# A change to a kernel

A Trainium2 kernel in raw Bass. Each change is traced through the code before it is run; then its result is given, and at the end why.

## The inputs

From the reference program:

~~~python
D_MODEL = 2048
BATCH = 1
SEQ = 256
DEPTH = 2
HEAD_DIM = 128
MIX_WIDTH = 2048
Q_BLOCK = 128
ROPE_THETA = 10000.0
EPS = 1e-6
MASKED = -1e30
FORCED = 1e9
NSA_HEADS = 8
NSA_KV_GROUPS = 2
NSA_CMP_LEN = 32
NSA_CMP_STRIDE = 16
NSA_CMP_HIDDEN = 256
NSA_SEL_LEN = 64
NSA_SEL_TOPN = 16
NSA_WINDOW = 512
DIFF_HEADS = 4
DIFF_QK_DIM = 64
DIFF_V_DIM = 128
DSA_HEADS = 12
DSA_KV_HEADS = 4
IDX_HEADS = 16
IDX_DIM = 64
DSA_TOPK_MAX = 256
MEM_HEADS = 4
MEM_LEN = 256
EVEN_SPLITS = (
    NSA_HEADS * HEAD_DIM,
    6 * NSA_KV_GROUPS * HEAD_DIM,
    NSA_HEADS * 3,
    NSA_HEADS * HEAD_DIM,
    DIFF_HEADS * 2 * DIFF_QK_DIM,
    DIFF_HEADS * 2 * DIFF_QK_DIM,
    DIFF_HEADS * DIFF_V_DIM,
    DIFF_HEADS * DIFF_V_DIM,
    MEM_HEADS * HEAD_DIM,
    MEM_HEADS * HEAD_DIM,
)
EVEN_IN = sum(EVEN_SPLITS)
ODD_IN = sum(ODD_SPLITS)
DEPTH_2 = 1
POOL_WIDTH = 1024
POOL_WINDOWS = (2, 4, 8, 16)
POOL_GROUPS = len(POOL_WINDOWS)
POOL_GROUP = POOL_WIDTH // POOL_GROUPS
def setup_inputs(seed=0):
    out = dict(first_inputs(seed))
    for name, value in second_inputs(seed + 1).items():
        if name != "x":
            out[name + "_2"] = value
    return out
def setup_inputs(seed=0):
    import zlib
    import numpy as np
    out = dict(_drawn_inputs(seed))
    spreads = {}
    factors = {'norm_gain': 3.049,
     'mem_norm_gain': 8.0,
     'mem_qk_gain': 8.0,
     'nsa_qk_gain': 8.0,
     'diff_qk_gain': 5.539,
     'diff_lambda': 7.103,
     'diff_subln_gain': 6.381,
     'dsa_qk_gain': 8.0,
     'g_mix_2': 4.806,
     'g_cross_2': 8.0,
     'g_mem_2': 8.0,
     'g_ffn_2': 64.0,
     'g_final_2': 7.839}
    for name, (base, spread) in spreads.items():
        noise = np.random.default_rng([zlib.crc32(name.encode()), seed]).standard_normal(out[name].shape)
        drawn = base * np.exp(spread * noise) if base else spread * noise
        out[name] = __import__('jax').numpy.asarray(drawn.astype(out[name].dtype))
    for name, factor in factors.items():
        out[name] = (out[name] * factor).astype(out[name].dtype)
    return out
~~~

## The kernel

This version passes the check below. Parts that the changes do not touch are left out, as marked.

~~~python
import math
from contextlib import ExitStack
import concourse.bass as bass
from concourse import mybir
import numpy as np
F32 = mybir.dt.float32
F32R = mybir.dt.float32r
BF16 = mybir.dt.bfloat16
I32 = mybir.dt.int32
U32 = mybir.dt.uint32
ALU = mybir.AluOpType
ACT = mybir.ActivationFunctionType
AX = mybir.AxisListType.X
P = 128
D = 2048
S = 256
# ... lines 17 to 29 left out
SG = 64
SD = S - SG
EA_KV, EA_G, EA_Z, EB, EM, EVEN_IN = 1024, 2560, 2584, 3608, 5656, 6680
OI, OZ, OM, ODD_IN = 2560, 3664, 5200, 6224
def tables():
# ... lines 35 to 69 left out
    pairs = np.zeros((P, 2, P), f)
    for i in range(P):
        pairs[i, 0, i % SG] = 1.0
        pairs[i, 1, SG + i % SG] = 1.0
    out["pairs"] = pairs
# ... lines 75 to 84 left out
def build_in(nc, A, out, ctx):
    def sb(name, shape, dt=F32):
        return ctx.enter_context(nc.sbuf_tensor(name, shape, dt))
    def sem(name):
        return ctx.enter_context(nc.semaphore(name))
    ps = ctx.enter_context(nc.psum_tensor("ps", [P, 8, 512], F32))
# ... lines 91 to 109 left out
    def W(off, *shape):
        n = int(np.prod(shape))
        assert off + n <= WORK, (off, shape)
        v = work[:, off:off + n]
        if len(shape) == 2:
            v = v.rearrange("p (a b) -> p a b", a=shape[0])
        elif len(shape) == 3:
            v = v.rearrange("p (a b c) -> p a b c", a=shape[0], b=shape[1])
        return v
# ... lines 119 to 125 left out
    norm_var = sem("norm_var")
    norm_sd = sem("norm_sd")
    norm_r = sem("norm_r")
    over = sem("over")
    both = sem("both")
    handed = sem("handed")
    vbd_in = sem("vbd_in")
    blk_hi = sem("blk_hi")
    blk_lo = sem("blk_lo")
    act_step = sem("act_step")
    dve_step = sem("dve_step")
    sq_ready = sem("sq_ready")
    sq_free = sem("sq_free")
    turn_ready = sem("turn_ready")
    turn_act = sem("turn_act")
    turn_dve = sem("turn_dve")
    s_ready = sem("s_ready")
    m_ready = sem("m_ready")
    p_ready = sem("p_ready")
    a_ready = sem("a_ready")
    t_ready = sem("t_ready")
    pt_ready = sem("pt_ready")
    o_ready = sem("o_ready")
    o_used = sem("o_used")
    rel_ready = sem("rel_ready")
    relu_done = sem("relu_done")
    rel_used = sem("rel_used")
    const_in = sem("const_in")
    mem_in = sem("mem_in")
    mem_half = sem("mem_half")
    late_in = sem("late_in")
    bank_done = sem("bank_done")
    quarter_sq = sem("quarter_sq")
    rows_act = sem("rows_act")
    rows_dve = sem("rows_dve")
# ... lines 161 to 166 stand in the diff
    h_in = sem("h_in")
    y_set = sem("y_set")
    picked = sem("picked")
    landed_e = [sem(f"landed_e{b}") for b in range(5)]
    paired = sem("paired")
    pick_in = sem("pick_in")
    row_in = [sem(f"row_in{b}") for b in range(3)]
    row_used = sem("row_used")
    x_away = sem("x_away")
    x_back = sem("x_back")
    row_gelu = sem("row_gelu")
    row_c = sem("row_c")
    joined = sem("joined")
    half_hi = sem("half_hi")
    half_lo = sem("half_lo")
    ident_in = sem("ident_in")
    gated = sem("gated")
    fin_g = sem("fin_g")
    fin_mul = sem("fin_mul")
    fin_r = sem("fin_r")
    x_in = sem("x_in")
    fin_in = sem("fin_in")
    fin_sum = sem("fin_sum")
    fin_var = sem("fin_var")
    fin_sd = sem("fin_sd")
    dve_out = sem("dve_out")
    mix_hi = sem("mix_hi")
    mix_ready = sem("mix_ready")
    mix_lo = sem("mix_lo")
    gelu_done = sem("gelu_done")
    sums_done = sem("sums_done")
    cmp_ready = sem("cmp_ready")
    comp_mm = sem("comp_mm")
    comp_soft = sem("comp_soft")
    comp_exp = sem("comp_exp")
# ... lines 202 to 236 left out
    class OutGemm:
        def __init__(self, w, parts, columns):
            self.first, self.parts = len(items) // 4, parts
            self.act0, self.dve0 = evacs[-1]
            self.steps = [[(j, c, j == part[0], j == part[-1]) for c in cols for j in part]
                          for part, cols in zip(parts, columns)]
# ... lines 243 to 246 left out
        def part(self, p):
# ... lines 248 to 267 left out
    def part(name, k):
# ... lines 269 to 272 left out
    g_memkv[0] = Gemm(part("mem_w_kv", 0), 0, 1024, ("split2", MKV, MV[0]))
    g_memkv[1] = Gemm(part("mem_w_kv", 1), 0, 1024, ("split2", MKV1, MV1))
    g_m[0] = Gemm(part("even_w", EM), 0, EVEN_IN - EM, M_PROJ)
    g_akv = Gemm(part("even_w", EA_KV), 0, EA_G - EA_KV, A_PROJ[:, :, EA_KV:EA_G])
    g_b = Gemm(part("even_w", EB), 0, EM - EB, B_PROJ)
    g_aq = Gemm(part("even_w", 0), 0, EA_KV, A_PROJ[:, :, 0:EA_KV])
# ... lines 279 to 284 left out
    g_gz = Gemm(part("even_w", EA_G), 0, EB - EA_G, A_PROJ[:, :, EA_G:EB], STEP_GZ)
    g_out[0] = OutGemm(part("w_out", 0), ((2, 3), (0, 1)), ((0, 1, 2, 3), (2, 3, 0, 1)))
    g_m[1] = Gemm(part("odd_w", OM), 0, ODD_IN - OM, M_PROJ, order=(2, 3, 0, 1))
    g_ci = Gemm(part("odd_w", OI), 0, OZ - OI, C_PROJ[:, :, OI:OZ], STEP_CI)
    g_c = Gemm(part("odd_w", 0), 0, OI, C_PROJ)
    g_cz = Gemm(part("odd_w", OZ), 0, OM - OZ, C_PROJ[:, :, OZ:OM])
    g_out[1] = OutGemm(part("w_out", 1), ((3,), (0, 1, 2)), ((0, 1, 2, 3), (3, 0, 1, 2)))
    D_PROJ = W(4096, NT, 4096)
    g_in2 = Gemm(part("w_in_2", 0), 0, 4096, D_PROJ, order=(3, 0, 1, 2))
    g_out2 = OutGemm(part("w_out_2", 0), ((0, 1), (2, 3)), ((0, 1, 2, 3), (0, 1, 2, 3)))
# ... lines 295 to 299 left out
    g_xk = Gemm(part("w_ck_2", 0), 0, 512, XKV[:, :, 0:512], rows=mT)
    g_xq = Gemm(part("w_cq_2", 0), 0, 512, XQ, norm=14)
    g_xv = Gemm(part("w_cv_2", 0), 0, 512, XKV[:, :, 512:1024], rows=mT)
# ... lines 303 to 314 left out
    QTR = 32
    PARTS = E1 // QTR
    order = [("U", 0), ("U", 1)]
    for q in range(PARTS):
        order.append(("V", q))
        if q + 2 < PARTS:
            order.append(("U", q + 2))
    u_first = [n_static + QTR * order.index(("U", q)) for q in range(PARTS)]
    v_first = [n_static + QTR * order.index(("V", q)) for q in range(PARTS)]
    LASTU = PARTS - 2
    END_BANKS = (4, 5, 6, 7, 0, 1, 2, 3)
    c_first = [QTR * q for q in range(PARTS)]
# ... lines 327 to 468 left out
    plan["xk"] = head_turn(heads_of(XKV, 0, 4), XKT)
    plan["xq"] = head_turn(heads_of(XQ, 0, 4), XQT, DH ** -0.5)
    cross_units = plain_units(
        4, lambda h: XQT[:, h], lambda h: XKT[:, h],
        lambda h: (lambda c_: XKV[:, c_, 512 + h * DH:512 + (h + 1) * DH]),
        lambda t, h: Y[:, t, h * DH:(h + 2) * DH])
    plan["ax"] = Attention([cross_units[u] for u in (0, 2, 1, 3)])
    PX, PXT = W(SCR, 4, 2, S), W(20784, 4, 4 * P)
    plan["y3"] = row_turn(Y, None, (0,))
    plan["x4"] = row_turn(Y, G_FFN)
    SQUARES = 192
    TG = 8
    STEPS = S // TG
    STEPS = SD // TG
    CTS = [W(QTR * SD * q, QTR, SD) for q in range(2)]
    E1T = W(20064, S)
    E2T = W(20320, S)
    GT = W(20576, S)
    def WB(off, *shape):
        return W(off, int(np.prod(shape)) // 2).bitcast(BF16)
    TP = TG // 2
    hot_r = WB(12288, 2, TP, P, 2).rearrange("p (b u r j) -> p b u r j", b=2, u=TP, j=2)
    hot_e = WB(13312, 2, TP, E1, 2).rearrange("p (b u e j) -> p b u e j", b=2, u=TP, j=2)
    hot_g = WB(14336, 2, TP, 3, E1, 2).rearrange("p (b u n e j) -> p b u n e j", b=2, u=TP, n=3, j=2)
    GATES = WB(17408, SD // 2, 3, 2).rearrange("p (u n j) -> p u n j", n=3, j=2)
    E1B, E2B = [WB(17696 + 96 * k, SD // 2, 2).rearrange("p (u j) -> p u j", j=2) for k in range(2)]
    IOTA_B = WB(17888, P, 2).rearrange("p (r j) -> p r j", j=2)
    REST = W(18016, 2, SD)
    KEPT = PARTS - 1
    PIECES = 8
    STAGE = W(18528, 2, KEPT * QTR * TG)
    GBUF = W(12288, STEPS, QTR, TG)
    gates_kept = nc.dram_tensor("gates_kept", (P, KEPT, STEPS, QTR * TG), F32, kind="Internal").ap()
    ROWS = [W(22912, D), W(18432, D), x[:, 1]]
    HROW, GROW = W(20864, D), W(22912, D)
# ... lines 504 to 510 stand in the diff
    V16 = W(12288, NT, 16, 16)
    RANKS = W(12800, 3, 256)
    CAND = W(13312, 8, 64)
    LIMIT = W(13568, 256)
    ROW_OF = WB(13824, 16, 16).rearrange("p (a k) -> p a k", a=16)
    I16B = WB(13952, NT, 2, 8, 16, 2).rearrange("p (t j x r) -> p t j x r", t=NT, j=2, r=2)
    RANKB = WB(14464, 2, NT, 8, 16).rearrange("p (j t h k) -> p j t h k", j=2, t=NT, h=8)
    SC16 = W(15360, NT, 8, 16)
    OTHER = 18432
    PICK = WB(8192, 8, 256).rearrange("p (h x) -> p h x", h=8)
    KEYS = W(16128, NT, 3, P)
    SKN = W(16896, 2, P)
    MXK = W(16896, NT, 8)
    I16U = W(17152, NT * 16, 16).bitcast(U32)
    CI16U = W(17664, 3, NT * 8, 16).bitcast(U32)
    plan["sk"] = Turn([([SKN[:, j] for j in range(2)], [(SKT, (0, P), (0, 2 * P), None)])])
    plan["keys"] = Turn([([KEYS[:, t, 0] for t in range(NT)] + [KEYS[:, t, 1] for t in range(NT)],
                          [(W(20064, 2 * S), (0, P), (0, 2 * S), None)]),
                         ([KEYS[:, t, 2] for t in range(NT)], [(GT, (0, P), (0, S), None)])])
    mk_kept = nc.dram_tensor("mk_kept", (P, 4, S), F32, kind="Internal").ap()
    mv_kept = nc.dram_tensor("mv_kept", (P, NT, 512), F32, kind="Internal").ap()
    raw_e = nc.alloc_sbuf_tensor_at("raw_e", [P, 5, 2048], F32, offset=RAW_AT)
    lo_e = nc.alloc_sbuf_tensor_at("lo_e", [P, 5, 2048], F32R, offset=RAW_AT)
    hi_e = nc.alloc_sbuf_tensor_at("hi_e", [P, 3, 2048], F32R, offset=RAW_AT + 4 * 5 * 2048)
    gsm = sb("gsm", [P, 4, P])
    c_more = nc.alloc_sbuf_tensor_at("c_more", [P, 2 * S], F32R, offset=RAW_AT + 4 * (2 * RAW * 2048 + 4 * S + WORK + P + P // 2))
    c_hole = nc.alloc_sbuf_tensor_at("c_hole", [P, 2 * SD], F32R, offset=RAW_AT + 4 * (2 * RAW * 2048 + 4 * S + 20480))
    C = [c_parts[:, 0], c_parts[:, 1], c_more, c_hole]
    IOTA = gsm[:, 3]
    PICKS, PICK_OF, AROW, CROW = gsm[:, 0, 0:SG], gsm[:, 0, SG:P], gsm[:, 1, 0:SG], gsm[:, 1, SG:P]
    LAM = W(11264, 4, 64)
    GFIN = W(16384, D)
    XG, XG1 = W(4096, 1024), W(8192, D)
    posi = sb("posi", [P, NT], I32)
    inv2 = sb("inv2", [P, 16])
    block = ctx.enter_context(nc.Block())
    @block.sync
    def _(sp):
        for t in range(NT):
            sp.dma_start(Y[:, t, 0:D // 2], A["mem"][t * P:(t + 1) * P, 0:D // 2]).then_inc(mem_half, 16)
        for n in range(n_static):
            it = items[n]
            if n == 1:
                for t in range(NT):
                    sp.dma_start(Y[:, t, D // 2:D], A["mem"][t * P:(t + 1) * P, D // 2:D]).then_inc(mem_in, 16)
            if n >= RAW:
                sp.wait_ge(item_used, n - RAW + 1)
            dst = raw[:, n % RAW, 0:it.size]
            sp.dma_start(dst, it.src).then_inc(landed[n % RAW], 16)
            if n == RAW - 1:
                for t in range(NT):
                    sp.dma_start(x[:, t], A["x"][0, t * P:(t + 1) * P]).then_inc(x_in, 16)
        uu = A["w_u_t"]
        vv = A["w_v_2"][0].rearrange("(r c) d -> c r d", c=E1)
        for n, (what, q) in enumerate(order):
            of = uu if what == "U" else vv
            for m in range(QTR):
# ... lines 568 to 573 stand in the diff
    AT_MK_ROOTS, AT_MK_HEADS, AT_MK_TURN = 2, 3, 5
    AT_MEM_ROOTS, AT_MEM_HEADS, AT_MEM_TURN, AT_MEM = 2, 3, 4, 6
    AT_RAW, AT_K, AT_K_ROOTS, AT_K_HEADS = 13, 17, 19, 20
    AT_B_SQUARES, AT_B_ROOTS, AT_B_HEADS, AT_B_TURN, AT_B, AT_BLK = 24, 26, 27, 31, 35, 36
    AT_AQ, AT_AQ_ROOTS, AT_AQ_HEADS = 40, 42, 43
    AT_CH, AT_SUB, AT_SUB_ROOTS, AT_SUB_HEADS, AT_KCN, AT_ROWS = 47, 48, 49, 50, 49, 52
    AT_CMP, AT_CMP_ROOTS, AT_CMP_HEADS, AT_KCT, AT_GATES, AT_QK = 51, 52, 53, 56, 58, 57
    AT_DQ_TURN, AT_DK_TURN, AT_MIX, AT_DILATED = 20, 27, 29, 30
    AT_C_SILU = 44
    AT_ANGLES, AT_POOL, AT_POOLED, AT_DQ, AT_DK = 6, 10, 14, 18, 26
    AT_ROPE, AT_TURN, AT_SCORES, AT_SQUARES, AT_C_KEYS, AT_ROOTS, AT_HEADS = 13, 17, 21, 26, 30, 36, 37
    class Steps:
        def __init__(self, eng, s):
            self.eng, self.s, self.n, self.phase = eng, s, 0, 0
            self.sq = 0
            self.pairs = 0
            self.hands = 0
        def done(self, ins):
            self.n += 1
            ins.then_inc(self.s, 1)
            self.eng.wait_ge(self.s, self.n)
        def meet(self):
            self.arrive()
            self.wait_all()
        def arrive(self):
            self.phase += 1
            self.eng.drain().then_inc(over, 1)
        def wait_all(self):
            self.eng.wait_ge(over, 3 * self.phase)
        def begin(self, g):
            self.slot, self.base = -1, g if isinstance(g, int) else 4 * g.first
        def until(self, slot):
            while self.slot < slot:
                yield
        def meet_at(self, slot):
            self.arrive()
            yield from self.until(slot)
            self.wait_all()
        def pair_at(self, slot):
            self.pairs += 1
            self.eng.drain().then_inc(both, 1)
            yield from self.until(slot)
            self.eng.wait_ge(both, 2 * self.pairs)
        def pair(self):
            self.pairs += 1
            self.eng.drain().then_inc(both, 1)
            self.eng.wait_ge(both, 2 * self.pairs)
# ... lines 621 to 634 left out
    def _(pe):
# ... lines 636 to 665 left out
        def gemm(g, side=None, turned=None, turning=None):
# ... lines 667 to 702 left out
            pairs = n_full // 2 if n_full >= 4 and side is None and not turned and not turning else 0
            if pairs:
# ... lines 705 to 710 left out
                with pe.Fori(first, pairs) as r:
# ... lines 712 to 714 left out
            for i in range(2 * pairs, len(g.widths)):
# ... lines 716 to 718 left out
        def out_part(g, p, rows=None, ahead=0, turning=None, side=None, after=None):
            first, sum0, steps = g.part(p)
# ... lines 721 to 1149 left out
        def activations(i, s, q):
            e = u_first[q] - n_static + 4 * i + s
            pe.wait_ge(lo_done, 4 * i + (u_first[q] + s + 1))
            pe.wait_ge(sums_done, 4 * i + (q * QTR + s + 1))
# ... lines 1154 to 1174 left out
        def outputs(i, s, q, first, last):
# ... lines 1176 to 1181 left out
            for b in banks:
                if first and b == 2 and q == 0:
                    pe.wait_ge(kept, 2 + STEPS)
                if first and b == 0 and q <= LASTU:
                    pe.wait_ge(sums_done, 2 + QTR * (q + 2))
# ... lines 1187 to 1192 left out
                    pe.matmul(o, ch, wh, start=begins, stop=False, skip_group_check=True)
                    pe.matmul(o, ch, wl, start=False, stop=False, skip_group_check=True)
                    mm = pe.matmul(o, cl, wh, start=False, stop=ends_, skip_group_check=True)
                else:
                    c2 = C[s][:, P:S]
                    pe.matmul(o, c2, wh, start=begins, stop=False, skip_group_check=True)
                    mm = pe.matmul(o, c2, wl, start=False, stop=ends_, skip_group_check=True)
                if ends_ and b != banks[-1]:
                    mm.then_inc(bank_done, 1)
            mm.then_inc(item_used, 1)
        LOOPS = QTR // RAW
        for i in range(0, LOOPS):
            for s in range(RAW):
                activations(i, s, 0)
        st.take()
        turn(plan["keys"])
        pe.drain().then_inc(gate_ready, 2)
        for i in range(0, STEPS // RAW):
            for s in range(RAW):
                activations(i, s, 1)
                dense(i, s)
        for i in range(STEPS // RAW, LOOPS):
            for s in range(RAW):
                activations(i, s, 1)
        for q in range(PARTS):
            for s in range(RAW):
                outputs(0, s, q, s == 0, False)
            for i in range(1, LOOPS - 1):
                for s in range(RAW):
                    outputs(i, s, q, False, False)
            for s in range(RAW):
                outputs(LOOPS - 1, s, q, False, s == RAW - 1)
            if q < LASTU:
                pe.wait_ge(flushed, 2 * q + 2)
                for i in range(0, LOOPS):
# ... lines 1228 to 1239 stand in the diff
    def sm(a, n=1):
        return small[:, a:a + n]
    def hv(ap, h):
        return ap.rearrange("p (h d) -> p h d", h=h)
    def head_jobs(t, c0, n, dh, g, scale=1.0, rope=True, step=None):
        step = step or n
        return [(t[:, tile, c0 + h * dh:c0 + (h + step) * dh], step, dh, g, scale, rope, tile)
                for h in range(0, n, step) for tile in range(NT)]
    SCALE = DH ** -0.5
    J_mk = head_jobs(MKV, 0, 4, DH, 1, 1.0, False) + head_jobs(MKV1, 0, 4, DH, 2, 1.0, False)
    J_mq = head_jobs(M_PROJ, 0, 4, DH, 3, SCALE, False)
    J_b = head_jobs(B_PROJ, 0, 8, 64, 0, 64 ** -0.5) + head_jobs(B_PROJ, 512, 8, 64, 1)
    J_sub = head_jobs(Y, 1024, 4, DH, 2, 0.8, False)
    J_ak = head_jobs(A_PROJ, EA_KV + 512, 2, DH, 2) + head_jobs(A_PROJ, EA_KV + 1024, 2, DH, 3)
    J_aq = head_jobs(A_PROJ, 0, 8, DH, 0, SCALE, step=4)
    J_cmp = [(KCN[0:N_CMP], 2, DH, 1, 1.0, True, "cmp")]
    ROPE_A = W(24240, NT, 256)
    J_c = head_jobs(C_PROJ, 0, 12, DH, 0, SCALE, step=6) + head_jobs(C_PROJ, 1536, 4, DH, 1)
    ROPE = ROPE_A
    ROPE64 = W(23440, NT, 128)
    ROPE_IN = W(14496, NT, 256)
    ROPE64_IN = W(21632, NT, 128)
    @block.scalar
    def _(act):
        st = Steps(act, act_step)
        late = [0]
        sqs = [0]
        norms = [0]
        def load(dst, src):
            act.dma_start(dst, src).then_inc(late_in, 16)
            late[0] += 16
        def loaded():
            act.wait_ge(late_in, late[0])
        def split(q, s, size):
            e = 4 * q + s - n_static if isinstance(q, int) else -1
# ... lines 1275 to 1321 left out
        def out_part(g, p, rows=None, fore=0, turning=None, side=None):
            first, sum0, steps = g.part(p)
# ... lines 1324 to 1335 left out
        def norm_part(rows, slot, short, at):
            for t in range(NT):
                if slot == (0 if short else 1 + t):
                    act.activation(Y[:, t], rows[:, t], ACT.Square, accum_out=sm(NSUM + at + t)).then_inc(norm_sum, 1)
# ... lines 1340 to 1366 left out
        def attend_steps(T):
            N = len(T.units)
            lag = 2 if T.aside and T.rework else 1
            for r in range(N + lag):
                if r < N:
# ... lines 1372 to 1377 left out
                    for i in range(2):
                        e = act.activation(PB[:, n % 2, i, 0:w], ps[:, u["bank"], i * w:(i + 1) * w], ACT.Exp,
                                           bias=sm(NEG + 2 * (n % 4) + i), accum_out=sm(RSUM + 2 * (n % 4) + i))
# ... lines 1381 to 1392 left out
        def squares(jobs, sq=SQ):
            for j, (src, n, dh, *_, where) in enumerate(jobs):
# ... lines 1395 to 1400 left out
                act.activation(dst, src, ACT.Square).then_inc(sq_ready, 1)
# ... lines 1402 to 1422 left out
        def gain_rows(pairs):
            for slot, ap in pairs:
# ... lines 1425 to 1442 left out
        def scores_side():
# ... lines 1444 to 1446 left out
            for n in range(4):
                act.wait_ge(m_ready, first + n + 1)
                for i in range(2):
                    c = 2 * ((first + n) % 4) + i
                    e = act.activation(PX[:, n, i], ps[:, 4 + n, i * S:(i + 1) * S], ACT.Exp, bias=sm(NEG + c),
                                       accum_out=sm(RSUM + c))
# ... lines 1453 to 1775 left out
        def squared(j):
            act.wait_ge(evac_dve, co_dve0 + j + 1)
            for t in range(NT):
                act.activation(Y[:, t, j * 512:(j + 1) * 512], x[:, t, j * 512:(j + 1) * 512], ACT.Square,
                               accum_out=sm(SQUARES + 4 * t + j)).then_inc(quarter_sq, 1)
# ... lines 1781 to 1825 left out
        def activate(i, s, q):
            c = CTS[q % 2][:, bass.ds(4 * i + s, 1)].rearrange("p a t -> p (a t)")
            act.wait_ge(sums_done, 4 * i + (q * QTR + s + 3))
# ... lines 1829 to 1831 left out
        def keep(i, s):
            act.wait_ge(gate_used, 4 * i + (s + 3))
            act.wait_ge(gates_out[s % 2], 32 * i + 16 * (s // 2 + 1))
            act.activation(STAGE[:, s % 2].rearrange("p (e t) -> p e t", t=TG),
                           ps[:, 2 + 2 * (s % 2):4 + 2 * (s % 2), :].rearrange("p a (t e) -> p e (a t)", t=TG // 2)[:, QTR:E1],
# ... lines 1837 to 1845 left out
        def high(i, s, q):
            if not isinstance(i, int) or 4 * i + s >= 4 or q > LASTU:
                act.wait_ge(item_used, 4 * i + (v_first[q] + s - 3))
            if q > LASTU and isinstance(i, int) and i + s == 0:
                act.wait_ge(weighed, PIECES + 2 * QTR)
# ... lines 1851 to 1854 left out
        def u_part(q):
            if q == PARTS - 1:
                act.wait_ge(row_used, N_U)
# ... lines 1858 to 1864 left out
            for i in range(STEPS // RAW if q == 1 else 0, LOOPS - 1):
                for s in range(RAW):
                    u_split(i, s, q)
                    activate(i, s, q)
            for s in range(RAW):
                if q == 0 and s == RAW - 2:
                    st.pair()
                    act.activation(SC16, SC16, ACT.Exp)
                    st.pair()
                    act.activation(IOTA_B, IOTA.unsqueeze(2).broadcast_to([P, P, 2]), ACT.Copy).then_inc(paired, 1)
                u_split(LOOPS - 1, s, q)
                if q > 0 and s == RAW - 1:
                    high(0, 0, q - 1)
                    high(0, 1, q - 1)
                if q > 0 or s < RAW - 2:
                    activate(LOOPS - 1, s, q)
        LOOPS = QTR // RAW
        settle()
        u_part(0)
        turn(plan["keys"])
        st.pair()
        for pair, keys in ((E1B, E1T), (E2B, E2T)):
            act.activation(pair, keys[:, 0:SD].rearrange("p (u j) -> p u j", j=2), ACT.Copy).then_inc(paired, 1)
        act.drain().then_inc(kept, 2)
        for b in range(2):
            act.drain().then_inc(gates_out[b], 16)
        for s in (RAW - 2, RAW - 1):
            activate(LOOPS - 1, s, 0)
        u_part(1)
        for q in range(PARTS):
            def v_step(i, s, last=False):
                if not (last and s >= 2):
                    high(i + (s + 2) // 4, (s + 2) % 4, q)
                elif q == LASTU:
                    high(0, s - 2, q + 1)
                if not (last and s >= 2 and q == PARTS - 1):
# ... lines 1901 to 1907 stand in the diff
                        if i + s == 0 and q == 0:
                            for b in range(2):
                                act.wait_ge(gates_out[b], 16 + 16 * STEPS // 2)
                        if i + s == 0 and q == 1:
                            act.wait_ge(weighed, PIECES + QTR)
                        v_step(i, s)
                        fetch(2 * q + 1, 4 * i + s - 1)
                for i in range(3, 5 if q == 0 else LOOPS - 1):
                    for s in range(RAW):
                        v_step(i, s)
                if q == 0:
                    act.wait_ge(weighed, PIECES)
                    for i in range(5, LOOPS - 1):
                        for s in range(RAW):
                            v_step(i, s)
                            fetch(2, 4 * (i - 5) + s)
            else:
                for s in range(RAW):
                    v_step(0, s)
                for i in range(1, LOOPS - 1):
                    for s in range(RAW):
                        v_step(i, s)
            for s in range(RAW):
                v_step(LOOPS - 1, s, True)
            if q < LASTU:
                u_part(q + 2)
        def root(t):
            act.wait_ge(fin_var, t + 1)
            act.activation(sm(138 + t), sm(136 + t), ACT.Sqrt).then_inc(fin_sd, 1)
        def left(t, src):
            act.wait_ge(fin_r, t + 1)
            act.activation(x[:, t, 0:1024], src, ACT.Copy, scale=sm(136 + t)).then_inc(act_out, 1)
            act.wait_ge(act_out, t + 1)
# ... lines 1941 to 1948 stand in the diff
                           ).then_inc(fin_sum, 1)
        joined_square(0)
        root(0)
        joined_square(1)
        act.wait_ge(fin_mul, 2)
        left(0, XG)
        joined_square(2)
# ... lines 1956 to 1961 stand in the diff
    def _(pool):
        pool.wait_ge(h_ready, 1)
        pool.dma_start(HROW[0:SG], HROW[SG:P]).then_inc(h_in, 16)
        pool.wait_ge(evac_act, pq_act0 + 4)
        pool.tensor_copy(YSUM[SG:P], x[SG:P, 1].rearrange("p (a t) -> p a t", t=SG)).then_inc(y_set, 1)
        pool.memset(YSUM[0:SG], 0.0).then_inc(y_set, 1)
        pool.wait_ge(y_set, 2)
        pool.memset(x[SG:P, 1], 0.0).then_inc(y_set, 1)
        pool.wait_ge(y_set, 3)
        pool.dma_start(x_kept, x[:, 1]).then_inc(x_away, 16)
        pool.wait_ge(picked, 2)
        pool.dma_start(gsm[0:SG, 0], gsm[SG:P, 2]).then_inc(pick_in, 16)
        pool.wait_ge(pick_in, 16)
        for n in range(N_ROWS):
            if n == 1:
                for b in range(2):
                    pool.wait_ge(gates_out[b], 16 + 16 * STEPS // 2)
            if n == 2:
                pool.wait_ge(x_away, 16)
            if n >= 3:
                pool.wait_ge(row_used, n - 2)
            k = n % N_U
            pool.indirect_dma_start(ROWS[n % 3], None, A["w_u_rows"] if n < N_U else A["w_v_2"][0],
                                    bass.IndirectOffsetOnAxis(ap=PICKS[:, k:k + 1].bitcast(U32), axis=0)
                                    ).then_inc(row_in[n % 3], 16)
# ... lines 1987 to 1992 stand in the diff
            pool.tensor_tensor(XG[:, piece], x[:, 0, piece], GFIN[:, piece], ALU.mult).then_inc(fin_mul, 1)
    @block.vector
    def _(dve):
        st = Steps(dve, dve_step)
        done = st.done
        sqs = [0]
        reworked = [0]
        norms = [0]
        def split(q, s, size):
            dve.wait_ge(hi_done, 4 * q + (s + 1))
            e = 4 * q + s - n_static if isinstance(q, int) else -1
            if e >= 0:
                dve.tensor_tensor(lo_e[:, e % 5], raw_e[:, e % 5], hi_e[:, e % 3].bitcast(F32),
                                  ALU.subtract).then_inc(lo_done, 1)
                return
            dve.tensor_tensor(w_lo[:, s, 0:size], raw[:, s, 0:size], w_hi[:, s, 0:size].bitcast(F32),
                              ALU.subtract).then_inc(lo_done, 1)
        deferred = []
        def settle():
            if deferred:
                n = deferred.pop() + 2
                split(n // 4, n % 4, items[n].size if n < n_static else 2048)
        def ahead(n, last=False):
            settle()
            if last:
                deferred.append(n)
                return
            n += 2
            split(n // 4, n % 4, items[n].size if n < n_static else 2048)
        turns = {}
        def turn_pair(name):
            if name not in turns:
                turns[name] = turn_steps(plan[name])
            next(turns[name])
        def gemm(g, side=None, turned=None, turning=None, normed=False):
# ... lines 2028 to 2052 left out
        def out_part(g, p, rows=None, fore=0, turning=None, side=None):
            first, sum0, steps = g.part(p)
# ... lines 2055 to 2197 left out
        def qk_steps(jobs, mid, rope_table, at=None, off0=0, scratch=(SQ, TA, TB_, TAB)):
# ... lines 2199 to 2680 left out
        def choose():
# ... lines 2682 to 2726 left out
            for j in range(2):
                for t in range(NT):
# ... lines 2729 to 2731 left out
                    pairs = PICK.rearrange("p h (a k r) -> p (h a) k r", a=16, r=2)
                    done(dve.tensor_tensor(pairs, pairs, I16B[:, t, j].unsqueeze(2).broadcast_to([P, P, 8, 2]), ALU.mult))
# ... lines 2734 to 2748 left out
        for g in range(4):
            for j in range(4):
# ... lines 2751 to 2757 left out
                if g == 0 and j == 3:
                    dve.scalar_tensor_tensor(out=HROW[SG:P], in0=x[SG:P, 1], scalar=sm(NR + 1)[SG:P], in1=GROW[SG:P],
# ... lines 2760 to 2769 left out
        LOOPS = QTR // RAW
# ... lines 2771 to 2779 left out
        for n in range(QTR - 2):
# ... lines 2781 to 2800 left out
        def hots(m):
            i, s = m // RAW, m % RAW
            dve.wait_ge(gate_ready, m + 1)
            pairs = slice(TP * m, TP * m + TP)
            dve.tensor_tensor(hot_e[:, s % 2], IOTA_B.unsqueeze(1).broadcast_to([P, TP, E1, 2]),
                              E2B[:, pairs].unsqueeze(2).broadcast_to([P, TP, E1, 2]), ALU.is_equal
                              ).then_inc(hv_ready, 1)
            dve.tensor_tensor(hot_r[:, s % 2], IOTA_B.unsqueeze(1).broadcast_to([P, TP, P, 2]),
                              E1B[:, pairs].unsqueeze(2).broadcast_to([P, TP, P, 2]), ALU.is_equal
                              ).then_inc(rows_ready, 1)
            dve.wait_ge(hv_ready, 4 * i + (s + 1))
            dve.tensor_tensor(hot_g[:, s % 2], hot_e[:, s % 2].unsqueeze(2).broadcast_to([P, TP, 3, E1, 2]),
                              GATES[:, pairs].unsqueeze(3).broadcast_to([P, TP, 3, E1, 2]), ALU.mult
                              ).then_inc(hot_ready, 1)
        def weigh(i, s):
            dve.wait_ge(gate_ready, 4 * i + (s + 3))
            c = CTS[0][:, :, bass.ds(4 * TG * i + TG * s, TG)]
            dve.tensor_tensor(c, c, ps[:, 2 + 2 * (s % 2):4 + 2 * (s % 2), :].rearrange(
                "p a (t e) -> p e (a t)", t=TG // 2)[:, 0:QTR], ALU.mult).then_inc(gate_used, 1)
        def weigh_four(i, s):
            c = CTS[1][:, bass.ds(16 * i + 4 * s, 4)].rearrange("p a (n t) -> p a n t", t=TG)
            dve.tensor_tensor(c, c, GBUF[:, :, bass.ds(16 * i + 4 * s, 4)].rearrange("p n a t -> p a n t"), ALU.mult
                              ).then_inc(weighed, 1)
        def weigh_item(i, s, q):
            dve.wait_ge(gelu_done, 4 * i + (2 + QTR * q + s + 1))
            c = CTS[q % 2][:, bass.ds(4 * i + s, 1)].rearrange("p a (n t) -> p (a n) t", t=TG)
            dve.tensor_tensor(c, c, GBUF[:, :, bass.ds(4 * i + s, 1)].rearrange("p n a t -> p (n a) t"), ALU.mult
                              ).then_inc(weighed, 1)
        def low_c(i, s, q):
            dve.wait_ge(c_hi_done, 4 * i + (c_first[q] + s + 1))
            c = CTS[q % 2][:, 4 * i + s]
            dve.tensor_tensor(C[s][:, S:S + P], c[:, 0:P], C[s][:, 0:P].bitcast(F32), ALU.subtract)
            dve.tensor_tensor(C[s][:, SD:S], c[:, P:SD], C[s][:, P:SD].bitcast(F32), ALU.subtract
                              ).then_inc(c_lo_done, 1)
        def rows():
            dve.wait_ge(h_in, 16)
            for n in range(N_U):
                dve.wait_ge(row_in[n % 3], 16 * (n // 3 + 1))
                dve.tensor_tensor_reduce(ROWS[n % 3], ROWS[n % 3], HROW, 1.0, 0.0, ALU.mult, ALU.add,
                                         AROW[:, n:n + 1]).then_inc(row_used, 1)
                yield
            dve.wait_ge(row_gelu, 1)
            dve.tensor_tensor(CROW, CROW, PICK_OF, ALU.mult).then_inc(row_c, 1)
            dve.wait_ge(row_c, 1)
            dve.wait_ge(y_set, 3)
            for n in range(N_U, N_ROWS):
                dve.wait_ge(row_in[n % 3], 16 * (n // 3 + 1))
                dve.wait_ge(row_used, n)
                dve.scalar_tensor_tensor(out=YSUM, in0=ROWS[n % 3].rearrange("p (a t) -> p a t", t=SG),
                                         scalar=CROW[:, n - N_U:n - N_U + 1], in1=YSUM, op0=ALU.mult, op1=ALU.add
                                         ).then_inc(row_used, 1)
                yield
# ... lines 2853 to 2859 stand in the diff
            for m in range(QTR):
                i, s = m // RAW, m % RAW
                if m + 1 < STEPS:
                    hots(m + 1)
                if m == QTR - 1:
                    low_c(0, 0, 0)
                    low_c(0, 1, 0)
                add_halves(i, s, 1)
                u_split(i, s, 1)
                if m < STEPS:
                    weigh(i, s)
        def u_part(q):
            dve.wait_ge(gates_in, 16 * PIECES * q)
            for m in range(QTR):
                i, s = m // RAW, m % RAW
                if m == QTR - 1:
                    low_c(0, 0, q - 1)
                    low_c(0, 1, q - 1)
                add_halves(i, s, q)
                u_split(i, s, q)
                if m > 0:
                    weigh_item((m - 1) // RAW, (m - 1) % RAW, q)
                take_rows(("U", q), m)
            weigh_item(LOOPS - 1, RAW - 1, q)
        GT2, REST2 = GT[:, 0:SD].rearrange("p (u j) -> p u j", j=2), REST.rearrange("p k (u j) -> p k u j", j=2)
        done(dve.tensor_copy(GATES[:, :, 0], GT2))
        done(dve.tensor_tensor(REST2[:, 0], GT2, GATES[:, :, 0], ALU.subtract))
        done(dve.tensor_copy(GATES[:, :, 1], REST2[:, 0]))
        done(dve.tensor_tensor(REST2[:, 1], REST2[:, 0], GATES[:, :, 1], ALU.subtract))
        done(dve.tensor_copy(GATES[:, :, 2], REST2[:, 1]))
        dve.wait_ge(paired, 3)
        hots(0)
        u_split(LOOPS - 1, RAW - 1, 0)
        dve.scalar_tensor_tensor(out=gsm[SG:P, 0:3:2, 0:SG].bitcast(U32),
                                 in0=KEYS[SG:P, 1, 0].rearrange("p (a k) -> p a k", a=2), scalar=float(E1),
                                 in1=KEYS[SG:P, 1, 1].rearrange("p (a k) -> p a k", a=2), op0=ALU.mult, op1=ALU.add
                                 ).then_inc(picked, 1)
        dve.tensor_copy(gsm[SG:P, 0:3:2, SG:P], KEYS[SG:P, 1, 2].rearrange("p (a k) -> p a k", a=2)).then_inc(picked, 1)
        weave()
        for q in range(PARTS):
            def v_step(i, s, last=False):
                if not (last and s >= 2):
                    low_c(i + (s + 2) // 4, (s + 2) % 4, q)
                elif q == LASTU:
                    low_c(0, s - 2, q + 1)
                if not (last and (s >= 2 and q == PARTS - 1 or s == 3 and q != LASTU)):
                    split(i + (v_first[q] // 4 + (s + 2) // 4), (s + 2) % 4, 2048)
            for m in range(QTR):
                i, s = m // RAW, m % RAW
                v_step(i, s, i == LOOPS - 1)
                if q == 0 and 3 <= i < 5:
                    if m == 3 * RAW:
                        dve.wait_ge(gates_in, 16 * PIECES)
                        dve.wait_ge(gelu_done, 2 + 2 * QTR)
                    weigh_four(i - 3, s)
                take_rows(("V", q), m)
            def bank_ends(b):
                if b != END_BANKS[-1]:
                    dve.wait_ge(bank_done, 2 * q + b + 1 if q < LASTU else 2 * LASTU + END_BANKS.index(b) + 1)
                else:
                    dve.wait_ge(item_used, v_first[q] + QTR)
                xs = x[:, b // 4, (b % 4) * 512:(b % 4 + 1) * 512]
                return dve.tensor_tensor(xs, xs, ps[:, b, :], ALU.add)
            if q < LASTU:
                for b in range(2):
                    bank_ends(b).then_inc(flushed, 1)
                split(LOOPS - 1 + v_first[q] // 4 + 1, 1, 2048)
# ... lines 2927 to 2932 stand in the diff
            dve.wait_ge(fin_sd, t + 1)
# ... lines 2934 to 2941 stand in the diff
        dve.wait_ge(fin_in, 32)
        joined_gain(0)
        variance(0)
        joined_gain(1)
        inverse(0)
        dve.wait_ge(fin_add, 8)
        dve.wait_ge(fin_r, 1)
# ... lines 2949 to 2959 stand in the diff
    from concourse.bass_utils import run_bass_kernel_spmd as _run
    c = np.ascontiguousarray
    a = {k: np.asarray(v) for k, v in inputs.items()}
    a["ffn_row"] = c(a["g_ffn_2"][0])
    rows = [a.pop("mem_norm_gain")[None], a.pop("norm_gain")] + [
        a.pop(k) for k in ("g_mix_2", "g_mem_2", "g_cross_2", "g_ffn_2")]
    a["gains"] = c(np.concatenate(rows).reshape(7, KC, P).transpose(2, 0, 1))
    a["pool_scale_2"] = c(a["pool_scale_2"].reshape(8, P).T)
    a["positions_2"] = c(a["positions_2"].reshape(NT, P).T)
    a["pe_t"] = c(a.pop("nsa_cmp_pos")[0].transpose(2, 0, 1))
    a["cmp_w2"] = c(a.pop("nsa_cmp_w2")[0].reshape(2, 2, P, P).transpose(2, 0, 1, 3))
    a["sub_keys"] = c(np.stack([a.pop("sub_keys_1_2")[0], a.pop("sub_keys_2_2")[0]]))
    a["mem"], a["mem_2"] = a["mem"][0], a["mem_2"][0]
    def cut(w, step=COLS):
        rows, width = w.shape
        out_ = []
        for c0 in range(0, width, step):
            g = w[:, c0:c0 + step]
            out_.append(g.reshape(rows // (4 * P), 4, P, g.shape[1]).transpose(0, 2, 1, 3).reshape(-1))
        return np.concatenate(out_)
    for l in range(2):
        a[f"mem_w_kv.{l}"] = cut(a["mem_w_kv"][l])
        a[f"w_out.{l}"] = cut(a["w_out"][l])
    del a["mem_w_kv"], a["w_out"]
    w = a.pop("even_w_in")[0]
    for c0, c1, step in ((EM, EVEN_IN, COLS), (EB, EM, COLS), (EA_KV, EA_G, COLS), (0, EA_KV, COLS), (EA_G, EB, STEP_GZ)):
        a[f"even_w.{c0}"] = cut(w[:, c0:c1], step)
    w = a.pop("odd_w_in")[0]
    for c0, c1, step in ((OM, ODD_IN, COLS), (OI, OZ, STEP_CI), (0, OI, COLS), (OZ, OM, COLS)):
        a[f"odd_w.{c0}"] = cut(w[:, c0:c1], step)
    for k in ("w_in_2", "w_out_2", "w_ck_2", "w_cv_2", "w_cq_2"):
        a[f"{k}.0"] = cut(a.pop(k)[0])
    a["w_co_2"] = cut(a["w_co_2"][0]).reshape(4, P, 2048)
    a["w_pq_2"] = cut(a["w_pq_2"][0]).reshape(4, 4, P, 2048)
    a["cmp_w1"] = c(a.pop("nsa_cmp_w1")[0].reshape(2, 4, 8, P, CMP_HID).transpose(0, 1, 3, 2, 4)).reshape(2, 4, P, 2048)
# ... lines 2995 to 3007 left out
~~~

## The check

Each version is built for the chip and then run in the instruction-level simulator with its race detector on. The run must end, and the outputs must be finite and agree with the reference within bounds. A version can fail by a data race, a semaphore race, a deadlock, NaN or inf, wrong values, a read of memory that it has not written, or a refusal by the build. The simulator fills memory that was never written with NaN and refuses most reads of bytes that still belong to an earlier tile.

## Change 1, to the kernel above

~~~diff
--- before.py
+++ after.py
@@ -161,6 +161,10 @@
     kept = sem("kept")
     gates_out = [sem(f"gates_out{b}") for b in range(2)]
     gates_in = sem("gates_in")
+    y_over = sem("y_over")
+    rows_added = sem("rows_added")
+    rows_squared = sem("rows_squared")
+    rows_gained = sem("rows_gained")
     weighed = sem("weighed")
     fin_add = sem("fin_add")
     h_ready = sem("h_ready")
@@ -504,7 +508,8 @@
     x_kept = nc.dram_tensor("x_kept", (P, D), F32, kind="Internal").ap()
     YSUM = gaps[:, :, :, SD:S].rearrange("p k n t -> p (k n) t")
     N_U, N_ROWS = P * SG // P, 2 * P * SG // P
-    PAIRS = W(12288, 2, P)
+    PAIRS = W(12288, P)
+    Y_OVER, X_ROWS = ROWS[0][SG:P], ROWS[1][SG:P]
     PQT = W(0, KC, S)
     SKT = W(4096, 2, P)
     SC = W(8192, NT, 16, P)
@@ -568,6 +573,8 @@
                 e = QTR * n + m
                 sp.wait_ge(item_used, n_static + e - 4 if e >= 4 else n_static + e - 3)
                 sp.dma_start(raw_e[:, e % 5], of[q * QTR + m]).then_inc(landed_e[e % 5], 16)
+        sp.wait_ge(row_used, N_ROWS)
+        sp.dma_start(Y_OVER.rearrange("p (a t) -> p a t", t=SG), YSUM[0:SG]).then_inc(y_over, 16)
         for t in range(NT):
             sp.wait_ge(dve_out, t + 1)
             sp.dma_start(out[0, t * P:(t + 1) * P, 1024:2048], x[:, t, 1024:2048]).then_inc(out_done, 16)
@@ -1228,12 +1235,9 @@
                     for s in range(RAW):
                         activations(i, s, q + 2)
         pe.wait_ge(fin_in, 32)
-        pe.wait_ge(row_used, N_ROWS)
         for n in range(4):
             pe.wait_ge(fin_add, n + 1)
-            pe.matmul(ps[:, 4 + n, :], PAIRS[:, 0], x[:, 1, n * 512:(n + 1) * 512], start=True, stop=False)
-            pe.matmul(ps[:, 4 + n, :].rearrange("p (a t) -> p a t", t=SG), PAIRS[:, 1], YSUM[:, 8 * n:8 * n + 8],
-                      start=False, stop=True).then_inc(joined, 1)
+            pe.matmul(ps[:, 4 + n, :], PAIRS, x[:, 1, n * 512:(n + 1) * 512], start=True, stop=True).then_inc(joined, 1)
     NSUM, NSD, NR = 186, 188, 190
     SS, RR, NEG, RSUM, RINV, LAMC, M8 = 0, 64, 132, 140, 148, 156, 168
     ANG_R, ANG_CS = W(18528, NT, 2, 16), W(19648 + 32, NT, 2, 16)
@@ -1901,7 +1905,7 @@
                     split(i + (v_first[q] // 4 + (s + 2) // 4), (s + 2) % 4, 2048)
             if q > LASTU:
                 act.dma_start(GFIN, A["g_final_2"].partition_broadcast(P)).then_inc(fin_in, 16)
-                act.dma_start(PAIRS, A["pairs"]).then_inc(fin_in, 16)
+                act.dma_start(PAIRS, A["pairs"][:, 0]).then_inc(fin_in, 16)
             if q < LASTU:
                 for i in range(3):
                     for s in range(RAW):
@@ -1941,8 +1945,13 @@
             act.dma_start(out[0, t * P:(t + 1) * P, 0:1024], x[:, t, 0:1024]).then_inc(out_done, 16)
         def joined_square(n):
             act.wait_ge(joined, n + 1)
-            act.activation(W(512 * (4 + n), 512), ps[:, 4 + n, :], ACT.Square, accum_out=sm(132 + n)).then_inc(fin_sum, 1)
+            act.activation(W(512 * (4 + n), 512)[0:SG], ps[0:SG, 4 + n, :], ACT.Square, accum_out=sm(132 + n)[0:SG]
+                           ).then_inc(fin_sum, 1)
         act.activation(sm(144), sm(145), ACT.Sqrt)
+        for n in range(4):
+            act.wait_ge(rows_added, n // 2 + 1)
+            act.activation(Y_OVER[:, n * 512:(n + 1) * 512], X_ROWS[:, n * 512:(n + 1) * 512], ACT.Square,
+                           accum_out=sm(132 + n)[SG:P]).then_inc(rows_squared, 1)
         for b in range(4):
             act.wait_ge(fin_add, 4 + b + 1)
             act.activation(W(512 * b, 512), x[:, 0, b * 512:(b + 1) * 512], ACT.Square, accum_out=sm(128 + b)
@@ -1956,6 +1965,7 @@
         joined_square(3)
         root(1)
         act.wait_ge(fin_g, 2)
+        act.wait_ge(rows_gained, 2)
         left(1, XG1[:, 0:1024])
         act.wait_ge(out_done, 64)
     @block.gpsimd
@@ -1987,6 +1997,11 @@
         pool.wait_ge(row_used, N_ROWS - 2)
         pool.dma_start(x[:, 1], x_kept).then_inc(x_back, 16)
         pool.wait_ge(fin_in, 32)
+        for b in range(2):
+            pool.wait_ge(rows_added, b + 1)
+            piece = slice(b * 1024, (b + 1) * 1024)
+            pool.tensor_tensor(XG1[SG:P, piece], X_ROWS[:, piece], GFIN[SG:P, piece], ALU.mult).then_inc(rows_gained, 1)
+            pool.wait_ge(rows_gained, b + 1)
         for b in range(2):
             pool.wait_ge(fin_add, 4 + b + 1)
             piece = slice(b * 512, (b + 1) * 512)
@@ -2853,7 +2868,7 @@
         rowing = rows()
         ROW_SHARE = {("V", 0): 22, ("U", 2): 20, ("V", 1): 22, ("U", 3): 20, ("V", 2): 22, ("V", 3): 22}
         def take_rows(part, m):
-            n, of = ROW_SHARE[part], QTR - 2
+            n, of = ROW_SHARE[part], QTR - 3 if part == ("V", 3) else QTR - 2
             for _ in range(min(m + 1, of) * n // of - min(m, of) * n // of):
                 next(rowing)
         def weave():
@@ -2927,6 +2942,8 @@
                 u_part(q + 2)
         def variance(t):
             dve.wait_ge(fin_sum, 4 * t + 4)
+            if t == 1:
+                dve.wait_ge(rows_squared, 4)
             done(dve.tensor_reduce(sm(136 + t), sm(128 + 4 * t, 4), AX, ALU.add))
             dve.tensor_scalar(sm(136 + t), sm(136 + t), 1.0 / D, EPS, ALU.mult, ALU.add).then_inc(fin_var, 1)
         def inverse(t):
@@ -2934,8 +2951,14 @@
             dve.reciprocal(sm(136 + t), sm(138 + t)).then_inc(fin_r, 1)
         def joined_gain(n):
             dve.wait_ge(fin_sum, 4 + n + 1)
-            dve.tensor_tensor(XG1[:, n * 512:(n + 1) * 512], ps[:, 4 + n, :], GFIN[:, n * 512:(n + 1) * 512], ALU.mult
-                              ).then_inc(fin_g, 1)
+            dve.tensor_tensor(XG1[0:SG, n * 512:(n + 1) * 512], ps[0:SG, 4 + n, :], GFIN[0:SG, n * 512:(n + 1) * 512],
+                              ALU.mult).then_inc(fin_g, 1)
+        dve.wait_ge(y_over, 16)
+        for n in range(2):
+            piece = slice(n * 1024, (n + 1) * 1024)
+            dve.tensor_tensor(X_ROWS[:, piece].rearrange("p (a t) -> p a t", t=SG),
+                              Y_OVER[:, piece].rearrange("p (a t) -> p a t", t=SG),
+                              YSUM[SG:P, 16 * n:16 * n + 16], ALU.add).then_inc(rows_added, 1)
         dve.wait_ge(x_back, 16)
         for n, b in enumerate(END_BANKS):
             bank_ends(b).then_inc(fin_add, 1)
@@ -2949,11 +2972,12 @@
         dve.scalar_tensor_tensor(out=x[:, 0, 1024:2048], in0=x[:, 0, 1024:2048], scalar=sm(136),
                                  in1=GFIN[:, 1024:2048], op0=ALU.mult, op1=ALU.mult).then_inc(dve_out, 1)
         joined_gain(2)
+        variance(1)
         joined_gain(3)
-        variance(1)
         inverse(1)
         dve.wait_ge(fin_r, 2)
         dve.wait_ge(fin_g, 4)
+        dve.wait_ge(rows_gained, 2)
         dve.tensor_scalar(x[:, 1, 1024:2048], XG1[:, 1024:2048], sm(137), None, ALU.mult).then_inc(dve_out, 1)
 def kernel(**inputs):
     from concourse import bacc as _bacc
~~~

### Trace

1. Hunks in order.
 - Four new semaphores: `y_over`, `rows_added`, `rows_squared`, `rows_gained`.
 - `PAIRS` shrinks to `W(12288, P)`. `Y_OVER`/`X_ROWS` name partitions 64-127 of `ROWS[0]`/`ROWS[1]`.
 - SP gains a DMA from `YSUM[0:SG]` to `Y_OVER`.
 - PE loses `wait_ge(row_used, N_ROWS)` and the second matmul into banks 4-7.
 - The ACT load of `pairs` takes plane 0 only.
 - `joined_square` covers partitions 0-63. Four new squares run over `X_ROWS`, and there is a wait before `left(1, ...)`.
 - Pool gains two multiplies into `XG1[SG:P]`.
 - `take_rows` divides by 29 for `("V", 3)`.
 - DVE: `variance(1)` waits `rows_squared`, `joined_gain` is halved, two adds are new, `variance(1)` moves ahead of `joined_gain(3)`, and a last wait is added.

2. Meaning of the removed matmul. `pairs[i, 0, i % SG]` sums partitions m and m+64 into output m < 64; `pairs[i, 1, SG + i % SG]` put `YSUM[m] + YSUM[m+64]` on output 64+m. The replacement moves `YSUM[0:64]` to partitions 64-127 and adds `YSUM[64:128]`: the same sum on the same partitions. Plane 0 has zeros in columns 64-127, so outputs 64-127 of banks 4-7 are now zero, and both readers are cut to `ps[0:SG, ...]`. `start=True, stop=True` makes each matmul a whole group. Values agree.

3. Shapes. `YSUM` is 32 groups of 64 per partition. `Y_OVER.rearrange("p (a t) -> p a t", t=SG)` is [64, 32, 64]. For piece n, 1024 columns are 16 groups, matching `YSUM[SG:P, 16 * n:16 * n + 16]`. `A["pairs"][:, 0]` is [128, 128], as is `PAIRS`. Both inputs of each DVE add and each Pool multiply start at partition 64, so the quadrant rule of the Trainium skill's VectorE page is met. All Pool operands are SBUF.

4. Does the row count still reach `N_ROWS`? `N_ROWS` = 2·128·64/128 = 128; the shares 22+20+22+20+22+22 give 128. With `of` = 29: m = 0 gives 22//29 = 0; m = 1 gives 44//29 - 0 = 1; m = 28 gives 22 - 616//29 = 22 - 21 = 1; m = 29 to 31 give 0. The last row runs at m = 28, so `row_used` reaches 128.

5. Is the `Y_OVER` DMA ordered? SP does `sp.wait_ge(row_used, N_ROWS)` first. Row 126 was the last in `ROWS[0]` (126 % 3 = 0), row 127 the last in `ROWS[1]`. Each indirect load is awaited through `row_in` before its row operation, and at 128 all reads and all `YSUM` updates are done. Source and destination are settled. Only reads of `YSUM` follow.

6. Could SP deadlock there? Before that wait SP issues all weight loads, gated by `item_used`. DVE waits for `y_over` only after its four parts of `v_step`, so PE gets its low halves and all loads proceed. The last row needs Pool loads that, from n = 3 on, are gated on `row_used` n-2 only. Nothing before `row_used` = 128 needs `y_over`.

7. DVE adds. `dve.wait_ge(y_over, 16)` covers the DMA, and through SP's wait the last `YSUM` write by DVE. The destination `X_ROWS` was last read by row 127, also before `row_used` 128. `rows_added` reaches 1, then 2.

8. ACT squares. n = 0, 1 wait for 1 and overwrite `Y_OVER` columns 0-1023, read by add 0; n = 2, 3 wait for 2 and overwrite 1024-2047, read by add 1. The input column ranges match too. The accumulators are columns 132-135, partitions 64-127; `joined_square` fills the same columns on 0-63. `variance(1)` reads all four columns after `fin_sum` >= 8 and `rows_squared` >= 4, so both halves are there.

9. Pool multiply: is `XG1` free? `XG1` is `W(8192, 2048)`, words 8192-10239. `CTS[1]` is 32·192 = 6144 words from 6144, up to 12287, so they overlap, and part 3 reads `CTS[1]`. The readers are ACT `high` and DVE `low_c`. For q = 3 the last `low_c` is at i = 7, s = 1, item 31, and it waits on `c_hi_done`, hence after ACT's high halves. The `rows_added` adds stand later in DVE's queue, after all `v_step`s. The skill's PSUM page says VectorE's queue is strict FIFO, so reads are finished before `rows_added` rises. Pool waits `rows_added, b + 1`. PE reads `C`, not `CTS`. The overlap closes.

10. `GFIN` for Pool: `pool.wait_ge(fin_in, 32)` stands before the multiplies, and the two increments of 16 are the `GFIN` and `PAIRS` loads, so 32 means both landed. Their words, 16384-18431 and 12288-12415, do not meet `ROWS[1]` (18432-20479). The smaller `PAIRS` stays inside its old range.

11. PE without the `row_used` wait. It no longer reads `YSUM`. Matmul n reads 512 columns of `x[:, 1]` after `fin_add` n+1. `END_BANKS` begins 4, 5, 6, 7, so increment n+1 is the evacuation of bank 4+n, and DVE has waited `x_back` first. Pool's restore of `x[:, 1]` waits `row_used` 126, after row 125, the last in `ROWS[2]`. Bank reuse and data are ordered.

12. The moved `variance(1)`: does it wait on something behind it? It needs `fin_sum` 8, from `joined_square(3)` on ACT, which needs `joined` 4 and the earlier `left(0, XG)`. That needs `fin_mul` 2 from Pool and `fin_r` 1 from `inverse(0)`, which precedes. None needs `joined_gain(3)`. Pool reaches `fin_mul` after `rows_added` 2 and `fin_add` 6, both given by DVE earlier. ACT's new squares wait only on `rows_added`, given before any `bank_ends` of the end. No cycle.

13. PSUM sharing: `joined_gain(3)` waits `fin_sum` 8, after ACT read bank 7; PE wrote it before `joined` 4. No two engines overlap in a bank there.

14. Last readers. `left(1, ...)` reads 128 partitions of `XG1[:, 0:1024]`: the lower half by `fin_g` 2, the upper by `rows_gained` 2, with scale `sm(137)` by `fin_r` 2. DVE's last scale waits `fin_g` 4 and `rows_gained` 2. Could `left(1)` overwrite `x[:, 1, 0:1024]` under a PE read? `fin_r` 2 follows `fin_sum` 8, thus `joined` 4: closed. `out_done` still collects four DMAs, 64.

15. Semaphores: each new one has one incrementing engine or DMA and rising thresholds; no clear. The total of hidden semaphores cannot be formed; four more is small growth.

16. Weighing. No fault stands. The riskiest access is Pool's early write of `XG1[SG:P]` over `CTS[1]`, closed by `pool.wait_ge(rows_added, b + 1)` behind DVE's last `low_c`. Residual doubt lies in omitted lines, such as the layout of `gaps`. The forecast is that the version passes.

Verdict before the run: it passes the check (chance of passing: 88 in 100).

### Result

The version passed the check. It also gave the right result on a Trainium2 chip.

## Why change 1 passed

A near version failed with a data race:

~~~text
RaceCondition: Serialization hazard (Pool instruction with Q7 core 0 reading SBUF partitions 64-79 then Pool instruction with Q7 core 4 reading SBUF partitions 64-79): the earlier instruction is Pool instruction #142 and engine Pool is only synchronized with Pool instructions through #8 when the current instruction issues; two Q7 cores both reading, or both writing, the same 16 SBUF partitions at the same time can corrupt data and hang the Pool engine (seen on trn2 hardware). Make the Pool engine wait for the earlier instruction's completion before it issues the current one.
Earlier instruction:
[cut]
~~~

From that version to this one:

~~~diff
--- before.py
+++ after.py
@@ -2002,4 +2002,5 @@
             piece = slice(b * 1024, (b + 1) * 1024)
             pool.tensor_tensor(XG1[SG:P, piece], X_ROWS[:, piece], GFIN[SG:P, piece], ALU.mult).then_inc(rows_gained, 1)
+            pool.wait_ge(rows_gained, b + 1)
         for b in range(2):
             pool.wait_ge(fin_add, 4 + b + 1)
~~~

The place that could most easily have broken is the new Pool loop over `XG1[SG:P, piece]`. Those multiplies start at partition 64, so their Q7 cores are counted from there and core 0 works on partitions 64-79. The loop after it multiplies `x[:, 0, piece]` by `GFIN[:, piece]` from partition 0, where core 4 works on partitions 64-79. Both read SBUF there.

The near version lacked only `pool.wait_ge(rows_gained, b + 1)`. Its message names the pair: Q7 core 0 reading partitions 64-79, then Q7 core 4 reading the same partitions, with Pool synchronized with its own instructions only through #8 while the earlier one is #142. The later loop's `pool.wait_ge(fin_add, 4 + b + 1)` is met by DVE and says nothing of Pool's multiply.

With the added line, Pool waits for `rows_gained` 1 and then 2, each raised when its multiply completes, before it issues anything further. The rule, from the message, is that two cores must not both read or both write the same 16 partitions at once. The GPSIMD page supports the cause: consecutive Pool instructions are not a barrier between cores.

The passing version also ran right on a chip; the near version's chip behaviour is not shown here.

The trace in hindsight. The forecast was right, but the trace never examined the deciding hazard. Step 9 quoted `pool.wait_ge(rows_added, b + 1)` and step 16 named it as the line that closes the riskiest access; that line guards the `CTS[1]` overlap. The added `pool.wait_ge(rows_gained, b + 1)` was nowhere weighed.

Step 12's "Pool reaches `fin_mul` after `rows_added` 2 and `fin_add` 6" is true but incomplete: Pool also needs `rows_gained` 2 before `fin_mul`, which its own multiplies raise, so no cycle arises.

Step 4's 128 recounts: 22+20+22+20+22+22. The pass settles, for the simulator, the doubt over the unprinted layout of `gaps`.

To carry over. When a change adds a Pool compute instruction starting at a partition other than 0, check that Pool waits for its completion before another Pool instruction with a different start partition reads the same partitions that it reads, or writes the same partitions that it writes, even if both only read.
